# MoBA attention: how the probability tiles are transposed and fed to the value product

A Trainium2 kernel in Tile, reviewed for correctness before it was run.

## The reference

~~~python
import math
import jax, jax.numpy as jnp
from jax import lax
import numpy as np
D_MODEL = 2048
BATCH = 1
SEQ = 256
DEPTH = 1
MOBA_HEADS = 8
MOBA_HEAD_DIM = 128
MOBA_WIDTH = MOBA_HEADS * MOBA_HEAD_DIM
MOBA_BLOCK = 256
MOBA_TOPK = 3
MOBA_Q_CHUNK = 32
DIFF_HEADS = 8
DIFF_QK_DIM = 64
DIFF_V_DIM = 2 * DIFF_QK_DIM
DIFF_QK_WIDTH = DIFF_HEADS * 2 * DIFF_QK_DIM
DIFF_WIDTH = DIFF_HEADS * DIFF_V_DIM
DIFF_Q_BLOCK = 128
ROPE_THETA = 10000.0
FFN_HIDDEN = ((8 * D_MODEL + 3 * 256 - 1) // (3 * 256)) * 256
LN_EPS = 1e-5
RMS_EPS = 1e-5
DEEPNORM_ALPHA = (2.0 * DEPTH) ** 0.25
DEEPNORM_BETA = (8.0 * DEPTH) ** -0.25
IN_SIZES = (MOBA_WIDTH, MOBA_WIDTH, MOBA_WIDTH,
            DIFF_QK_WIDTH, DIFF_QK_WIDTH, DIFF_WIDTH,
            D_MODEL, D_MODEL)
IN_COLS = sum(IN_SIZES)
IN_SPLITS = tuple(int(s) for s in np.cumsum(IN_SIZES)[:-1])
kernel_name = 'moba_diffattn_gated_deepnorm_block'
def _rope(t, pos):
    d = t.shape[-1]
    half = d // 2
    inv_freq = ROPE_THETA ** (-jnp.arange(half, dtype=jnp.float32) * 2.0 / d)
    ang = pos.astype(jnp.float32)[:, None] * inv_freq[None, :]
    shape = (pos.shape[0],) + (1,) * (t.ndim - 3) + (half,)
    cos = jnp.cos(ang).reshape(shape)
    sin = jnp.sin(ang).reshape(shape)
    tf = t.astype(jnp.float32)
    t1, t2 = tf[..., :half], tf[..., half:]
    return jnp.concatenate([t1 * cos - t2 * sin, t2 * cos + t1 * sin], axis=-1).astype(t.dtype)
def _layer_norm(t, g, b):
    tf = t.astype(jnp.float32)
    mu = jnp.mean(tf, axis=-1, keepdims=True)
    var = jnp.mean(jnp.square(tf - mu), axis=-1, keepdims=True)
    return ((tf - mu) * lax.rsqrt(var + LN_EPS) * g.astype(jnp.float32) + b.astype(jnp.float32)).astype(t.dtype)
def _moba_attention(q, k, v):
    B, S, H, Dh = q.shape
    nb = -(-S // MOBA_BLOCK)
    s_pad = nb * MOBA_BLOCK
    pad = ((0, 0), (0, s_pad - S), (0, 0), (0, 0))
    qh = jnp.pad(q, pad).astype(jnp.float32).transpose(0, 2, 1, 3)
    kb = jnp.pad(k, pad).astype(jnp.float32).transpose(0, 2, 1, 3).reshape(B, H, nb, MOBA_BLOCK, Dh)
    vb = jnp.pad(v, pad).astype(jnp.float32).transpose(0, 2, 1, 3).reshape(B, H, nb, MOBA_BLOCK, Dh)
    k_mean = jnp.mean(kb, axis=3)
    gate = jnp.einsum('bhsd,bhnd->bhsn', qh, k_mean)
    q_blk = jnp.arange(s_pad) // MOBA_BLOCK
    past = jnp.arange(nb)[None, :] < q_blk[:, None]
    gate = jnp.where(past[None, None], gate, -jnp.inf)
    topk = min(MOBA_TOPK, nb)
    _, sel = lax.top_k(gate, topk)
    sel_valid = jnp.arange(topk)[None, :] < q_blk[:, None]
    C = MOBA_Q_CHUNK
    n_chunk = s_pad // C
    q_c = qh.reshape(B, H, n_chunk, C, Dh).transpose(2, 0, 1, 3, 4)
    sel_c = sel.reshape(B, H, n_chunk, C, topk).transpose(2, 0, 1, 3, 4)
    valid_c = sel_valid.reshape(n_chunk, C, topk)
    scale = Dh ** -0.5
    bi = jnp.arange(B)[:, None, None, None]
    hi = jnp.arange(H)[None, :, None, None]
    key_off = jnp.arange(MOBA_BLOCK)
    def chunk_fn(args):
        c, qc, selc, validc = args
        kg = kb[bi, hi, selc]
        vg = vb[bi, hi, selc]
        s_sel = jnp.einsum('bhcd,bhcjkd->bhcjk', qc, kg) * scale
        s_sel = jnp.where(validc[None, None, :, :, None], s_sel, -jnp.inf).reshape(B, H, C, topk * MOBA_BLOCK)
        blk = (c * C) // MOBA_BLOCK
        k_own = lax.dynamic_index_in_dim(kb, blk, axis=2, keepdims=False)
        v_own = lax.dynamic_index_in_dim(vb, blk, axis=2, keepdims=False)
        s_own = jnp.einsum('bhcd,bhkd->bhck', qc, k_own) * scale
        q_off = (c * C) % MOBA_BLOCK + jnp.arange(C)
        s_own = jnp.where(key_off[None, :] <= q_off[:, None], s_own, -jnp.inf)
        p = jax.nn.softmax(jnp.concatenate([s_sel, s_own], axis=-1), axis=-1)
        p_sel = p[..., :topk * MOBA_BLOCK].reshape(B, H, C, topk, MOBA_BLOCK)
        p_own = p[..., topk * MOBA_BLOCK:]
        return (jnp.einsum('bhcjk,bhcjkd->bhcd', p_sel, vg)
                + jnp.einsum('bhck,bhkd->bhcd', p_own, v_own))
    out = lax.map(chunk_fn, (jnp.arange(n_chunk), q_c, sel_c, valid_c))
    out = out.transpose(1, 0, 3, 2, 4).reshape(B, s_pad, H * Dh)
    return out[:, :S]
def _diff_attention(q, k, v, lam, subln_w, lam_init):
    B, S, H, _, dq = q.shape
    dv = v.shape[-1]
    qh = q.astype(jnp.float32).transpose(0, 2, 3, 1, 4)
    kh = k.astype(jnp.float32).transpose(0, 2, 3, 1, 4)
    vh = v.astype(jnp.float32).transpose(0, 2, 1, 3)
    nq = S // DIFF_Q_BLOCK
    q_blocks = qh.reshape(B, H, 2, nq, DIFF_Q_BLOCK, dq).transpose(3, 0, 1, 2, 4, 5)
    kpos = jnp.arange(S)
    scale = dq ** -0.5
    def block_fn(args):
        i, qb = args
        s = jnp.einsum('bhmqd,bhmkd->bhmqk', qb, kh) * scale
        qpos = i * DIFF_Q_BLOCK + jnp.arange(DIFF_Q_BLOCK)
        s = jnp.where(kpos[None, :] <= qpos[:, None], s, -jnp.inf)
        p = jax.nn.softmax(s, axis=-1)
        a = p[:, :, 0] - lam * p[:, :, 1]
        return jnp.einsum('bhqk,bhkd->bhqd', a, vh)
    o = lax.map(block_fn, (jnp.arange(nq), q_blocks))
    o = o.transpose(1, 0, 3, 2, 4).reshape(B, S, H, dv)
    o = o * lax.rsqrt(jnp.mean(jnp.square(o), axis=-1, keepdims=True) + RMS_EPS)
    o = o * subln_w.astype(jnp.float32) * (1.0 - lam_init)
    return o.reshape(B, S, H * dv)
def _mixer(h, w_in, lambda_qk, subln_w, w_branch_a, w_branch_b, w_out, lam_init):
    B, S, _ = h.shape
    pos = jnp.arange(S)
    z = h @ w_in
    qa, ka, va, qb, kb, vb, ga, gb = jnp.split(z, IN_SPLITS, axis=-1)
    qa = _rope(qa.reshape(B, S, MOBA_HEADS, MOBA_HEAD_DIM), pos)
    ka = _rope(ka.reshape(B, S, MOBA_HEADS, MOBA_HEAD_DIM), pos)
    va = va.reshape(B, S, MOBA_HEADS, MOBA_HEAD_DIM)
    y_a = _moba_attention(qa, ka, va).astype(h.dtype)
    lq = lambda_qk.astype(jnp.float32)
    lam = jnp.exp(jnp.sum(lq[0] * lq[1])) - jnp.exp(jnp.sum(lq[2] * lq[3])) + lam_init
    qb = _rope(qb.reshape(B, S, DIFF_HEADS, 2, DIFF_QK_DIM), pos)
    kb = _rope(kb.reshape(B, S, DIFF_HEADS, 2, DIFF_QK_DIM), pos)
    vb = vb.reshape(B, S, DIFF_HEADS, DIFF_V_DIM)
    y_b = _diff_attention(qb, kb, vb, lam, subln_w, lam_init).astype(h.dtype)
    m = jax.nn.sigmoid(ga) * (y_a @ w_branch_a) + jax.nn.sigmoid(gb) * (y_b @ w_branch_b)
    return m @ w_out
def _swiglu(h, w_ffn_in, w_ffn_out):
    g, u = jnp.split(h @ w_ffn_in, 2, axis=-1)
    return (jax.nn.silu(g) * u) @ w_ffn_out
def setup_inputs(seed: int = 0) -> dict:
    key = jax.random.key(seed)
    ks = jax.random.split(key, 14)
    f32 = jnp.float32
    col_scale = np.ones((IN_COLS,), np.float32)
    starts = (0,) + IN_SPLITS
    for idx in (2, 5):
        col_scale[starts[idx]:starts[idx] + IN_SIZES[idx]] = DEEPNORM_BETA
    x = jax.random.normal(ks[0], (BATCH, SEQ, D_MODEL), f32)
    w_in = jax.random.normal(ks[1], (DEPTH, D_MODEL, IN_COLS), f32) * (D_MODEL ** -0.5) * jnp.asarray(col_scale)
    lambda_qk = 0.1 * jax.random.normal(ks[2], (DEPTH, 4, DIFF_QK_DIM), f32)
    diff_subln_w = 1.0 + 0.02 * jax.random.normal(ks[3], (DEPTH, DIFF_V_DIM), f32)
    w_branch_a = jax.random.normal(ks[4], (DEPTH, MOBA_WIDTH, D_MODEL), f32) * (MOBA_WIDTH ** -0.5) * DEEPNORM_BETA
    w_branch_b = jax.random.normal(ks[5], (DEPTH, DIFF_WIDTH, D_MODEL), f32) * (DIFF_WIDTH ** -0.5) * DEEPNORM_BETA
    w_out = jax.random.normal(ks[6], (DEPTH, D_MODEL, D_MODEL), f32) * (D_MODEL ** -0.5) * DEEPNORM_BETA
    ln1_g = 1.0 + 0.02 * jax.random.normal(ks[7], (DEPTH, D_MODEL), f32)
    ln1_b = 0.02 * jax.random.normal(ks[8], (DEPTH, D_MODEL), f32)
    w_ffn_in = jax.random.normal(ks[9], (DEPTH, D_MODEL, 2 * FFN_HIDDEN), f32) * (D_MODEL ** -0.5) * DEEPNORM_BETA
    w_ffn_out = jax.random.normal(ks[10], (DEPTH, FFN_HIDDEN, D_MODEL), f32) * (FFN_HIDDEN ** -0.5) * DEEPNORM_BETA
    ln2_g = 1.0 + 0.02 * jax.random.normal(ks[11], (DEPTH, D_MODEL), f32)
    ln2_b = 0.02 * jax.random.normal(ks[12], (DEPTH, D_MODEL), f32)
    return {'x': x, 'w_in': w_in, 'lambda_qk': lambda_qk, 'diff_subln_w': diff_subln_w,
            'w_branch_a': w_branch_a, 'w_branch_b': w_branch_b, 'w_out': w_out,
            'ln1_g': ln1_g, 'ln1_b': ln1_b, 'w_ffn_in': w_ffn_in, 'w_ffn_out': w_ffn_out,
            'ln2_g': ln2_g, 'ln2_b': ln2_b}
def reference(x, w_in, lambda_qk, diff_subln_w, w_branch_a, w_branch_b, w_out,
              ln1_g, ln1_b, w_ffn_in, w_ffn_out, ln2_g, ln2_b):
    h = x
    for l in range(DEPTH):
        lam_init = 0.8 - 0.6 * math.exp(-0.3 * l)
        mix = _mixer(h, w_in[l], lambda_qk[l], diff_subln_w[l], w_branch_a[l], w_branch_b[l], w_out[l], lam_init)
        h = _layer_norm(DEEPNORM_ALPHA * h + mix, ln1_g[l], ln1_b[l])
        h = _layer_norm(DEEPNORM_ALPHA * h + _swiglu(h, w_ffn_in[l], w_ffn_out[l]), ln2_g[l], ln2_b[l])
    return h
_drawn_inputs = setup_inputs
def setup_inputs(seed=0):
    import zlib
    import numpy as np
    out = dict(_drawn_inputs(seed))
    spreads = {}
    factors = {'lambda_qk': 4.948,
     'diff_subln_w': 30.608,
     'w_branch_a': 9.238,
     'ln1_g': 7.632,
     'ln1_b': 7.705,
     'ln2_g': 24.874,
     'ln2_b': 24.727}
    for name, (base, spread) in spreads.items():
        noise = np.random.default_rng([zlib.crc32(name.encode()), seed]).standard_normal(out[name].shape)
        drawn = base * np.exp(spread * noise) if base else spread * noise
        out[name] = __import__('jax').numpy.asarray(drawn.astype(out[name].dtype))
    for name, factor in factors.items():
        out[name] = (out[name] * factor).astype(out[name].dtype)
    return out
~~~

## The kernel before

This version passed the check below.

~~~python
import math
from contextlib import ExitStack
import numpy as np
import concourse.bass as bass
import concourse.tile as tile
from concourse import mybir
from concourse.masks import make_identity, make_causal_mask
from concourse._compat import with_exitstack
F32 = mybir.dt.float32
F32R = mybir.dt.float32r
AF = mybir.ActivationFunctionType
ALU = mybir.AluOpType
AX = mybir.AxisListType
P = 128
S = 256
NM = S // P
D = 2048
KD = D // P
HEADS = 8
HD = 128
WIDTH = HEADS * HD
HALF_A = 64
HALF_B = 32
FFN = 5632
KF = FFN // P
N = 512
NB_Z = 20
NB_D = D // N
NB_F = FFN // N
LN_EPS = 1e-5
RMS_EPS = 1e-5
ALPHA = 2.0 ** 0.25
LAM_INIT = 0.8 - 0.6 * math.exp(-0.3 * 0)
SCALE_A = 128.0 ** -0.5
SCALE_B = 64.0 ** -0.5
MASK = -1e30
WARM = 10
@with_exitstack
def decoder_block(ctx, tc, xT, x, wz, lam_qk, subln, wa, wb, wo, g1, b1, b1T, wf, wfp, wfo, g2, b2,
                  cs_a, cs_b, out):
    nc = tc.nc
    const = ctx.enter_context(tc.tile_pool(name="const", bufs=1))
    wp = ctx.enter_context(tc.tile_pool(name="wp", bufs=8))
    big = ctx.enter_context(tc.tile_pool(name="big", bufs=12))
    sp = ctx.enter_context(tc.tile_pool(name="sp", bufs=8))
    sm = ctx.enter_context(tc.tile_pool(name="sm", bufs=8))
    ps = ctx.enter_context(tc.tile_pool(name="ps", bufs=4, space=bass.MemoryType.PSUM))
    def bigt(shape, dt, name):
        return big.tile([P] + shape, dt, tag="big", name=name)
    def scr(name):
        return sp.tile([P, N], F32, tag="s", name=name)
    def small(name, n=4):
        return sm.tile([P, n], F32, tag="sm%d" % n, name=name)
    def acc(name):
        return ps.tile([P, N], F32, tag="acc", name=name)
    def tmp(name):
        return ps.tile([P, N], F32, tag="tmp", name=name)
    def split(src, hi, lo, eng=None):
        nc.scalar.copy(hi, src)
        (eng or nc.vector).tensor_sub(lo, src, hi)
    def split_weights(part, name, eng=None):
        wh = wp.tile([P, 2, N], F32R, tag="wh", name="wh" + name)
        wl = wp.tile([P, 2, N], F32R, tag="wl", name="wl" + name)
        split(part.rearrange("p (a n) -> p a n", n=N), wh, wl, eng)
        return wh, wl
    def weights(src, name, loads=1, pool=()):
        raw = wp.tile([P, 2048], F32, tag="raw", name="raw_" + name, bufs=3)
        for i in range(loads):
            c = slice(i * 2048 // loads, (i + 1) * 2048 // loads)
            nc.sync.dma_start(raw[:, c], src[:, c])
        for i in range(2):
            yield split_weights(raw[:, i * 1024:(i + 1) * 1024], "%d_%s" % (i, name),
                                nc.gpsimd if i in pool else None)
    def mm3(ac, xh, xl, wh, wl, start, stop):
        nc.tensor.matmul(ac, xh, wh, start=start, stop=False)
        nc.tensor.matmul(ac, xh, wl, start=False, stop=False)
        nc.tensor.matmul(ac, xl, wh, start=False, stop=stop)
    queue = []
    clock = [0]
    def later(delay, fn):
        queue.append((clock[0] + delay, fn))
        queue.sort(key=lambda e: e[0])
    def tick():
        clock[0] += 1
        if queue and queue[0][0] <= clock[0]:
            queue.pop(0)[1]()
    def product(src, kts, stat, name, load=None):
        accs = [acc("acc_%s_%d" % (name, m)) for m in range(NM)]
        for c in range(kts // 4):
            pairs = (load or weights)(src[c], "%s_%d" % (name, c))
            for i in range(2):
                wh, wl = next(pairs)
                for a in range(2):
                    kt = c * 4 + i * 2 + a
                    for m in range(NM):
                        xh, xl = stat(m, kt)
                        mm3(accs[m], xh, xl, wh[:, a, :], wl[:, a, :], kt == 0, kt == kts - 1)
                tick()
        return accs
    def product_by_rows(kts, pairs, stat, name, first, second):
        accs = [acc("acc_%s_%d" % (name, m)) for m in range(NM)]
        done = []
        for i in range(kts // 2):
            wh, wl = pairs(i)
            for a in range(2):
                kt = 2 * i + a
                done.append((kt, wh[:, a, :], wl[:, a, :]))
                xh, xl = stat(0, kt)
                mm3(accs[0], xh, xl, wh[:, a, :], wl[:, a, :], kt == 0, kt == kts - 1)
                first(kt)
        second(-1, accs)
        for kt, wh, wl in done:
            xh, xl = stat(1, kt)
            mm3(accs[1], xh, xl, wh, wl, kt == 0, kt == kts - 1)
            second(kt, accs)
        return accs
    warm = const.tile([P, N], mybir.dt.bfloat16, name="warm")
    nc.vector.memset(warm, 0.0)
    spark = small("spark")
    nc.vector.memset(spark, 0.0)
    nc.scalar.activation(spark, spark, AF.Exp)
    wps = tmp("warm")
    for i in range(WARM):
        nc.tensor.matmul(wps, warm[:, :P], warm, start=True, stop=True)
    xth = bigt([KD // 2, S], F32R, "xth0"), bigt([KD // 2, S], F32R, "xth1")
    xtl = bigt([KD // 2, S], F32R, "xtl0"), bigt([KD // 2, S], F32R, "xtl1")
    def x_part(k0, n):
        xs = sp.tile([P, n, S], F32, tag="s", name="xs%d" % k0)
        nc.sync.dma_start(xs, xT[:, k0 * S:(k0 + n) * S].rearrange("p (a t) -> p a t", t=S))
        return xs
    def split_x(xs, k0, n):
        h, o = k0 // 8, k0 % 8
        split(xs, xth[h][:, o:o + n, :], xtl[h][:, o:o + n, :])
    def weights_next(src, name):
        return weights(src, name, 2 if name.endswith("_0") else 1)
    def weights_and_x(src, name):
        c = int(name.split("_")[-1])
        for i in range(2):
            k0 = 4 * c + 2 * i
            raw = wp.tile([P, 2, N], F32, tag="raw", name="raw%d_%s" % (i, name), bufs=3)
            sv = src[:, i * 1024:(i + 1) * 1024].rearrange("p (a n) -> p a n", n=N)
            if k0 == 0:
                wh = wp.tile([P, 2, N], F32R, tag="wh", name="whf")
                wl = wp.tile([P, 2, N], F32R, tag="wl", name="wlf")
                xss = []
                for a in range(2):
                    xss.append(x_part(a, 1))
                    nc.sync.dma_start(raw[:, a, :], sv[:, a, :])
                for a in range(2):
                    split_x(xss[a], a, 1)
                    split(raw[:, a, :], wh[:, a, :], wl[:, a, :])
                yield wh, wl
            else:
                xs = x_part(k0, 2)
                nc.sync.dma_start(raw, sv)
                split_x(xs, k0, 2)
                yield split_weights(raw.rearrange("p a n -> p (a n)"), "%d_%s" % (i, name))
    def stat_x(m, kt):
        h, o = kt // 8, kt % 8
        return xth[h][:, o, m * P:(m + 1) * P], xtl[h][:, o, m * P:(m + 1) * P]
    tabs = sp.tile([P, 1024], F32, tag="tab", name="tabs", bufs=1)
    csa = tabs[:, 0:384].rearrange("p (m t d) -> p m t d", m=NM, t=3)
    csb = tabs[:, 384:576].rearrange("p (m t d) -> p m t d", m=NM, t=3)
    lq = tabs[:, 576:832].rearrange("p (a b) -> p a b", a=4)
    w8 = const.tile([P, HD], F32, name="w8")
    def bcast(ap, n):
        return bass.AP(tensor=ap.tensor, offset=ap.offset, ap=[[0, P], [1, n]])
    ident = const.tile([P, P], F32, name="ident")
    cmask = tabs[:, 832:960]
    mhalf = const.tile([P, 4], F32, name="mhalf")
    lam = const.tile([P, 4], F32, name="lam")
    def constants():
        nc.sync.dma_start(csa, cs_a)
        nc.sync.dma_start(csb, cs_b)
        nc.sync.dma_start(lq.rearrange("p a b -> p (a b)"), bcast(lam_qk, 256))
        nc.sync.dma_start(w8, bcast(subln, HD))
        make_identity(nc, ident)
        make_causal_mask(nc, cmask, MASK)
        nc.gpsimd.memset(mhalf, -0.5)
        nc.gpsimd.tensor_scalar(w8, w8, 1.0 - LAM_INIT, None, op0=ALU.mult)
        pr = scr("lam_pr")
        nc.vector.tensor_mul(pr[:, 0:64], lq[:, 0, :], lq[:, 1, :])
        nc.vector.tensor_mul(pr[:, 64:128], lq[:, 2, :], lq[:, 3, :])
        nc.vector.tensor_reduce(lam[:, 0:2], pr[:, 0:128].rearrange("p (a b) -> p a b", b=64), axis=AX.X, op=ALU.add)
        nc.scalar.activation(lam[:, 2:4], lam[:, 0:2], AF.Exp)
        nc.vector.tensor_sub(lam[:, 0:1], lam[:, 3:4], lam[:, 2:3])
        nc.vector.tensor_scalar(lam[:, 0:1], lam[:, 0:1], -LAM_INIT, None, op0=ALU.add)
    def rsqrt_of(dst, src, scale, eps):
        nc.gpsimd.tensor_scalar(dst, src, scale, eps, op0=ALU.mult, op1=ALU.add)
        n = dst.shape[-1]
        nc.gpsimd.tensor_tensor(dst, dst, mhalf[:, 0:n], op=ALU.pow)
    def rope(ac, m, cs, half, name):
        nh = N // (2 * half)
        z = ac.rearrange("p (h t d) -> p h t d", t=2, d=half)
        a = scr("ra_" + name)
        b = scr("rb_" + name)
        av = a.rearrange("p (h t d) -> p (h t) d", t=2, d=half)
        zv = ac.rearrange("p (h t d) -> p (h t) d", t=2, d=half)
        bv = b.rearrange("p (h t d) -> p h t d", t=2, d=half)
        def tab(i, n):
            return cs[:, m, i:i + 1, :].to_broadcast([P, n, half])
        nc.vector.tensor_tensor(av, zv, tab(0, 2 * nh), op=ALU.mult)
        nc.vector.tensor_tensor(bv[:, :, 0, :], z[:, :, 1, :], tab(2, nh), op=ALU.mult)
        nc.vector.tensor_tensor(bv[:, :, 1, :], z[:, :, 0, :], tab(1, nh), op=ALU.mult)
        nc.gpsimd.tensor_add(a, a, b)
        return a
    def transposed(src, name):
        t = tmp("tp_" + name)
        for h in range(4):
            nc.tensor.transpose(t[:, h * P:(h + 1) * P], src[:, h * P:(h + 1) * P], ident)
        return t
    def turn_blocks(rt, m, src):
        nc.vector.transpose(rt[:, :, m, :].rearrange("p b (h c) -> p h b c", c=32),
                            src.rearrange("p (h b c) -> p h b c", b=4, c=32))
    def turn_halves(rts, m, src, heads_inside=False):
        sv = src.rearrange("p (h b c) -> p h b c", b=4, c=32)
        for k, rt in enumerate(rts):
            if heads_inside:
                rv = rt.rearrange("p (b c m h) -> p m h b c", b=2, c=32, m=NM)[:, m]
            else:
                rv = rt.rearrange("p (b m h c) -> p m h b c", b=2, m=NM, c=32)[:, m]
            nc.vector.transpose(rv, sv[:, :, 2 * k:2 * k + 2, :])
    def move_halves(dst, rts):
        for i in range(4):
            for b in range(4):
                nc.sync.dma_start(dst(i)[32 * b:32 * b + 32], rts[b // 2][32 * i:32 * i + 32, b % 2 * S:(b % 2 + 1) * S])
    def move_blocks(dst, rt):
        for i in range(4):
            for b in range(4):
                nc.gpsimd.dma_start(dst[32 * b:32 * b + 32, i], rt[32 * i:32 * i + 32, b])
    def qk_block(blk, cs, half, qk, w, name):
        first = blk == 0
        accs = product(wz[blk], KD, stat_x, name, load={0: weights_and_x, 2: weights_next}.get(blk))
        if first:
            later(0, constants)
        rs = {}
        for m in range(NM):
            def turn(m=m):
                rs[m] = rope(accs[m], m, cs, half, "%s_%d" % (name, m))
            if first:
                later(1 + m, turn)
            else:
                turn()
        rts = [scr("rt_%s_%d" % (name, k)) for k in range(2)]
        def blocks():
            for m in range(NM):
                turn_halves(rts, m, rs[m], w == 0)
        later(3 if first else 1, blocks)
        later(10 if first else 8,
              lambda: move_halves(lambda i: qk[:, w, i], rts))
    def v_block(blk, v, g, name):
        accs = product(wz[blk], KD, stat_x, name)
        for m in range(NM):
            nc.scalar.copy(v[:, m, g * N:(g + 1) * N], accs[m])
    def q_of(qk, m, h, r=slice(0, P)):
        return qk[r, 0].rearrange("p i (c o) -> p (i c) o", o=2 * 4)[:, :, m * 4 + h]
    def k_of(qk, m, h, r=slice(0, P)):
        return qk[r, 1].rearrange("p i (m h c) -> p h m i c", m=NM, h=4)[:, h, 0:m + 1]
    mask_b = cmask.rearrange("p (o k) -> p o k", o=1)
    def softmax(sc, nh, kw, scale, name):
        s = scr("s_" + name)
        scv = sc[:, :nh * kw].rearrange("p (h k) -> p h k", k=kw)
        sv = s[:, :nh * kw].rearrange("p (h k) -> p h k", k=kw)
        if kw > P:
            nc.scalar.copy(sv[:, :, :kw - P], scv[:, :, :kw - P])
        nc.vector.tensor_tensor(sv[:, :, kw - P:], scv[:, :, kw - P:],
                                mask_b.to_broadcast([P, nh, P]), op=ALU.add)
        mx = small("mx_" + name)
        nc.vector.tensor_reduce(mx[:, :nh], sv, axis=AX.X, op=ALU.max)
        nc.vector.tensor_scalar(mx[:, :nh], mx[:, :nh], -scale, None, op0=ALU.mult)
        sums = small("sum_" + name)
        for h in range(nh):
            nc.scalar.activation(sv[:, h, :], sv[:, h, :], AF.Exp, bias=mx[:, h:h + 1], scale=scale,
                                 accum_out=sums[:, h:h + 1])
        nc.vector.reciprocal(sums[:, :nh], sums[:, :nh])
        return sv, sums
    def scale_rows(sv, r, nh, kw):
        nc.gpsimd.tensor_tensor(sv, sv, r[:, :nh].rearrange("p (h o) -> p h o", o=1).to_broadcast([P, nh, kw]),
                                op=ALU.mult)
    def scores(qk, m, heads, name):
        kw = (m + 1) * P
        t = tmp("sc_" + name)
        for i, h in enumerate(heads):
            nc.tensor.matmul(t[:, i * kw:(i + 1) * kw], q_of(qk, m, h), k_of(qk, m, h), start=True, stop=True)
        return t
    def p_transposed(p0, p1, name):
        t = tmp("pt_" + name)
        nc.tensor.transpose(t[:, 0:P], p0, ident)
        nc.tensor.transpose(t[:, P:2 * P], p1[:, 0:P], ident)
        nc.tensor.transpose(t[:, 2 * P:3 * P], p1[:, P:2 * P], ident)
        pt = scr("pT_" + name)
        nc.scalar.copy(pt[:, :3 * P], t[:, :3 * P])
        return pt
    def attn_a(g, qk, v, yh, yl):
        nm = "a%d" % g
        sr = {}
        def probs(m, hp):
            n = "%sm%d_%d" % (nm, m, hp)
            heads = range(4) if m == 0 else [2 * hp, 2 * hp + 1]
            s, r = softmax(scores(qk, m, heads, n), len(heads), (m + 1) * P, SCALE_A, n)
            scale_rows(s, r, len(heads), (m + 1) * P)
            sr[m, hp] = s
        def tps(hp):
            sr["t", hp] = [p_transposed(sr[0, 0][:, 2 * hp + i, :], sr[1, hp][:, i, :], "%s_%d" % (nm, 2 * hp + i))
                           for i in range(2)]
        def pv(hp):
            y = tmp("y_%s_%d" % (nm, hp))
            for i, pt in enumerate(sr["t", hp]):
                h = 2 * hp + i
                hc = slice((g * 4 + h) * HD, (g * 4 + h + 1) * HD)
                nc.tensor.matmul(y[:, i * S:(i + 1) * S], v[:, 0, hc], pt[:, 0:S], start=True, stop=False)
                nc.tensor.matmul(y[:, i * S + P:(i + 1) * S], v[:, 1, hc], pt[:, S:S + P], start=False, stop=True)
            hs = slice(g * 4 + 2 * hp, g * 4 + 2 * hp + 2)
            split(y.rearrange("p (h q) -> p h q", q=S), yh[:, hs, :], yl[:, hs, :])
        later(2, lambda: probs(0, 0))
        later(3, lambda: probs(1, 0))
        later(4, lambda: probs(1, 1))
        later(7, lambda: tps(0))
        later(8, lambda: tps(1))
        later(10, lambda: pv(0))
        later(11, lambda: pv(1))
    def combine(s0, r0, s1, r1, nh):
        c = small("cb")
        nc.vector.tensor_scalar(c[:, :nh], r1[:, :nh], lam[:, 0:1], None, op0=ALU.mult)
        for h in range(nh):
            nc.vector.tensor_scalar(s0[:, h, :], s0[:, h, :], r0[:, h:h + 1], None, op0=ALU.mult)
            nc.vector.scalar_tensor_tensor(s0[:, h, :], s1[:, h, :], c[:, h:h + 1], s0[:, h, :],
                                           op0=ALU.mult, op1=ALU.add)
        return s0
    def diff_probs(qk, m, heads, name):
        kw = (m + 1) * P
        t = [tmp("sc%d_%s" % (u, name)) for u in range(2)]
        for i, h in enumerate(heads):
            for u in range(2):
                r = slice(64 * u, 64 * u + 64)
                nc.tensor.matmul(t[u][:, i * kw:(i + 1) * kw], q_of(qk, m, h, r), k_of(qk, m, h, r),
                                 start=True, stop=True)
        (s0, r0), (s1, r1) = (softmax(t[u], len(heads), kw, SCALE_B, "%s_%d" % (name, u)) for u in range(2))
        return combine(s0, r0, s1, r1, len(heads))
    def attn_b(g, qk, v, yh, yl):
        nm = "b%d" % g
        st = {}
        def probs(m, hp):
            heads = range(4) if m == 0 else [2 * hp, 2 * hp + 1]
            st[m, hp] = diff_probs(qk, m, heads, "%sm%d_%d" % (nm, m, hp))
        def tps(hp):
            st["t", hp] = [p_transposed(st[0, 0][:, 2 * hp + i, :], st[1, hp][:, i, :], "%s_%d" % (nm, 2 * hp + i))
                           for i in range(2)]
        def pv():
            st["o"] = o = [tmp("o_%s_%d" % (nm, m)) for m in range(NM)]
            for h in range(4):
                pt = st["t", h // 2][h % 2]
                hc = slice((g * 4 + h) * HD, (g * 4 + h + 1) * HD)
                oc = slice(h * HD, (h + 1) * HD)
                nc.tensor.matmul(o[0][:, oc], pt[:, 0:P], v[:, 0, hc], start=True, stop=True)
                nc.tensor.matmul(o[1][:, oc], pt[:, P:2 * P], v[:, 0, hc], start=True, stop=False)
                nc.tensor.matmul(o[1][:, oc], pt[:, 2 * P:3 * P], v[:, 1, hc], start=False, stop=True)
            for m in range(NM):
                ss = small("ss_%s_%d" % (nm, m))
                on = scr("on_%s_%d" % (nm, m))
                for h in range(4):
                    oc = slice(h * HD, (h + 1) * HD)
                    nc.scalar.activation(on[:, oc], o[m][:, oc], AF.Square, accum_out=ss[:, h:h + 1])
                rsqrt_of(ss[:, :4], ss[:, :4], 1.0 / HD, RMS_EPS)
                for h in range(4):
                    oc = slice(h * HD, (h + 1) * HD)
                    nc.vector.scalar_tensor_tensor(on[:, oc], o[m][:, oc], ss[:, h:h + 1], w8, op0=ALU.mult,
                                                   op1=ALU.mult)
                st["on", m] = on
        def out_t(m):
            t = transposed(st["on", m], "on_%s_%d" % (nm, m))
            tv = t.rearrange("p (h q) -> p h q", q=P)
            split(tv, yh[:, g * 4:(g + 1) * 4, m * P:(m + 1) * P], yl[:, g * 4:(g + 1) * 4, m * P:(m + 1) * P])
        later(2, lambda: probs(0, 0))
        later(4, lambda: probs(1, 0))
        later(6, lambda: probs(1, 1))
        later(9, lambda: tps(0))
        later(11, lambda: tps(1))
        later(13, pv)
        later(17, lambda: out_t(0))
        later(18, lambda: out_t(1))
    ys = {}
    for kind, base, cs, half, fn in (("A", 0, csa, HALF_A, attn_a), ("B", 6, csb, HALF_B, attn_b)):
        v = bigt([NM, WIDTH], F32, "v" + kind)
        yh = bigt([HEADS, S], F32R, "yh" + kind)
        yl = bigt([HEADS, S], F32R, "yl" + kind)
        ys[kind] = (yh, yl)
        for g in range(2):
            qk = bigt([2, 4, S], F32, "qk%s%d" % (kind, g))
            qk_block(base + g, cs, half, qk, 0, "q%s%d" % (kind, g))
            qk_block(base + 2 + g, cs, half, qk, 1, "k%s%d" % (kind, g))
            v_block(base + 4 + g, v, g, "v%s%d" % (kind, g))
            fn(g, qk, v, yh, yl)
    def stat_y(kind):
        yh, yl = ys[kind]
        return lambda m, kt: (yh[:, kt, m * P:(m + 1) * P], yl[:, kt, m * P:(m + 1) * P])
    mth, mtl = [], []
    for j in range(NB_D):
        sg = {}
        for kind, base in (("A", 12), ("B", 16)):
            accs = product(wz[base + j], KD, stat_x, "g%s%d" % (kind, j))
            for m in range(NM):
                sg[kind, m] = scr("sg%s%d_%d" % (kind, j, m))
                nc.scalar.activation(sg[kind, m], accs[m], AF.Sigmoid)
        if j == 0:
            for m in range(NM):
                mth.append(bigt([KD, P], F32R, "mth%d" % m))
                mtl.append(bigt([KD, P], F32R, "mtl%d" % m))
        for kind, w in (("A", wa), ("B", wb)):
            accs = product(w[j], HEADS, stat_y(kind), "br%s%d" % (kind, j))
            for m in range(NM):
                nc.vector.tensor_mul(sg[kind, m], sg[kind, m], accs[m])
        for m in range(NM):
            nc.gpsimd.tensor_add(sg["A", m], sg["A", m], sg["B", m])
        if j < NB_D - 1:
            rts = [scr("rt_m%d_%d" % (j, k)) for k in range(2)]
            def blocks(sg=sg, rts=rts):
                for m in range(NM):
                    turn_halves(rts, m, sg["A", m])
            def moves(j=j, rts=rts):
                sts = [scr("st_m%d_%d" % (j, k)) for k in range(2)]
                move_halves(lambda i: sts[i // 2][:, i % 2 * S:(i % 2 + 1) * S], rts)
                def halves():
                    for m in range(NM):
                        for k, st in enumerate(sts):
                            def place(t):
                                return t[:, 4 * j:4 * j + 4, 64 * k:64 * k + 64].rearrange("p h (i c) -> p i h c", i=2)
                            split(st.rearrange("p (i m h c) -> p i m h c", i=2, m=NM, c=32)[:, :, m],
                                  place(mth[m]), place(mtl[m]))
                later(7, halves)
            later(1, blocks)
            later(8, moves)
            continue
        for m in range(NM):
            def stage(m=m, j=j, src=sg["A", m]):
                t = transposed(src, "m%d_%d" % (j, m))
                split(t.rearrange("p (h q) -> p h q", q=P), mth[m][:, 4 * j:4 * j + 4, :],
                      mtl[m][:, 4 * j:4 * j + 4, :])
            later(2, stage)
    hres = [bigt([D], F32, "hres%d" % m) for m in range(NM)]
    lng = bigt([D], F32, "ln1g")
    lnb = bigt([D], F32, "ln1b")
    for m in range(NM):
        nc.sync.dma_start(hres[m], x[m * P:(m + 1) * P, :])
    nc.sync.dma_start(lng, bcast(g1, D))
    nc.sync.dma_start(lnb, bcast(b1, D))
    stats = [const.tile([P, 5, 6], F32, name="stats%d" % m) for m in range(NM)]
    nstats = [0] * NM
    def residual(m, c, ac, scale=ALPHA):
        h = hres[m][:, c]
        nc.vector.scalar_tensor_tensor(h, h, scale, ac, op0=ALU.mult, op1=ALU.add)
        nc.vector.bn_stats(stats[m][:, nstats[m], :], h)
        nstats[m] += 1
    def cols(j):
        return slice(j * N, (j + 1) * N)
    def quarters(*slow):
        return [(j * N, (j + 1) * N, j in slow) for j in range(4)]
    b1t = const.tile([P, KD], F32, name="b1t")
    nc.sync.dma_start(b1t, b1T)
    hth = [None] * NM
    htl = [None] * NM
    last = [None]
    def ln1_rows(m, between):
        mv = small("mv_ln1_%d" % m)
        nc.vector.bn_aggr(mv[:, 2:4], stats[m].rearrange("p a b -> p (a b)")[:, :6 * nstats[m]])
        nstats[m] = 0
        rsqrt_of(mv[:, 0:1], mv[:, 3:4], 1.0, LN_EPS)
        between()
        nc.vector.scalar_tensor_tensor(mv[:, 1:2], mv[:, 2:3], -1.0, mv[:, 0:1], op0=ALU.mult, op1=ALU.mult)
        for j in range(NB_D):
            h = hres[m][:, cols(j)]
            nc.scalar.activation(h, h, AF.Identity, bias=mv[:, 1:2], scale=mv[:, 0:1])
            nc.vector.tensor_mul(h, h, lng[:, cols(j)])
    def ln1_turn(m, j):
        t = transposed(hres[m][:, cols(j)], "h%d_%d" % (m, j))
        for i in range(4):
            kt = 4 * j + i
            nc.scalar.activation(hth[m][:, kt, :], t[:, i * P:(i + 1) * P], AF.Identity, bias=b1t[:, kt:kt + 1])
        for i in range(4):
            kt = 4 * j + i
            last[0] = nc.vector.scalar_tensor_tensor(htl[m][:, kt, :], t[:, i * P:(i + 1) * P], b1t[:, kt:kt + 1],
                                                     hth[m][:, kt, :], op0=ALU.add, op1=ALU.subtract)
    def ln1_keep(m, j):
        h = hres[m][:, cols(j)]
        with tc.issue_after(last[0].ins):
            nc.vector.tensor_add(h, h, lnb[:, cols(j)])
    def stat_m(m, kt):
        return mth[m][:, kt, :], mtl[m][:, kt, :]
    early = {}
    def early_pairs(c):
        raw = wp.tile([P, 2048], F32, tag="raw", name="raw_fg0_%d" % c, bufs=3)
        nc.sync.dma_start(raw, wf[0][c])
        for i in range(2):
            def take(k=2 * c + i, i=i):
                both = bigt([4, N], F32R, "fg0_%d" % k)
                split(raw[:, i * 1024:(i + 1) * 1024].rearrange("p (a n) -> p a n", n=N), both[:, 0:2, :], both[:, 2:4, :])
                early[k] = both[:, 0:2, :], both[:, 2:4, :]
            later(1 + 2 * i, take)
    for j in range(NB_D - 1):
        if j == NB_D - 2:
            later(0, lambda: early_pairs(0))
            later(4, lambda: early_pairs(1))
        accs = product(wo[j], KD, stat_m, "o%d" % j)
        for m in range(NM):
            residual(m, cols(j), accs[m])
    def in_turn(src, name):
        def pairs():
            for c in range(KD // 4):
                yield from weights(src[c], "%s_%d" % (name, c))
        g = pairs()
        return lambda i: next(g)
    late_raw = {}
    def fg0_pair(i):
        if i not in early:
            if i % 2 == 0:
                late_raw[0] = wp.tile([P, 2048], F32, tag="raw", name="raw_fg0_%d" % (i // 2), bufs=3)
                nc.sync.dma_start(late_raw[0], wf[0][i // 2])
            early[i] = split_weights(late_raw[0][:, i % 2 * 1024:(i % 2 + 1) * 1024], "%d_fg0_%d" % (i % 2, i // 2))
        return early[i]
    last_o = NB_D - 1
    def second(kt, accs):
        if kt < 0:
            residual(0, cols(last_o), accs[0])
            hth[0], htl[0] = bigt([KD, P], F32R, "hth0"), bigt([KD, P], F32R, "htl0")
            ln1_rows(0, lambda: fg0_pair(4))
        elif kt == 10:
            fg0_pair(5)
        if kt in (8, 10, 12, 14):
            ln1_turn(0, kt // 2 - 4)
    def first0(kt):
        if kt in (8, 10, 12, 14):
            ln1_turn(1, kt // 2 - 4)
        if kt == 8:
            fg0_pair(7)
    def stat_h(m, kt):
        return hth[m][:, kt, :], htl[m][:, kt, :]
    with tc.manual_schedule(engines={mybir.EngineType.PE, mybir.EngineType.DVE, mybir.EngineType.Activation}):
        accs = product_by_rows(KD, in_turn(wo[last_o], "o%d" % last_o), stat_m, "o%d" % last_o, lambda kt: None, second)
        residual(1, cols(last_o), accs[1])
        hth[1], htl[1] = bigt([KD, P], F32R, "hth1"), bigt([KD, P], F32R, "htl1")
        ln1_rows(1, lambda: fg0_pair(6))
        ga = product_by_rows(KD, fg0_pair, stat_h, "fg0", first0, lambda kt, accs: None)
    for m in range(NM):
        for j in range(NB_D):
            later(10 + 2 * (m * NB_D + j), lambda m=m, j=j: ln1_keep(m, j))
    SEVEN = (2, 4)
    forms = []
    def row_forms():
        ns = len(SEVEN)
        full = bigt([NM, 2 * ns, P], F32, "hfull")
        fs = bigt([4, ns, P], F32, "forms")
        hl = bigt([2, 4, ns, P], F32R, "formshl")
        for m in range(NM):
            for n, i in enumerate(SEVEN):
                nc.vector.tensor_add(full[:, m, 2 * n:2 * n + 2, :], hth[m][:, 2 * i:2 * i + 2, :], htl[m][:, 2 * i:2 * i + 2, :])
        a = [[full[:, m].rearrange("p (n t) q -> p n t q", t=2)[:, :, t, :] for t in range(2)] for m in range(NM)]
        nc.vector.tensor_add(fs[:, 0], a[1][0], a[1][1])
        nc.vector.tensor_sub(fs[:, 1], fs[:, 0], a[0][0])
        nc.vector.tensor_sub(fs[:, 2], a[0][0], a[1][0])
        nc.vector.tensor_sub(fs[:, 3], a[0][1], fs[:, 1])
        split(fs, hl[:, 0], hl[:, 1])
        forms.append(hl)
    def stat_s(f, n):
        return forms[0][:, 0, f - 1, n, :], forms[0][:, 1, f - 1, n, :]
    def load_pair(j, i):
        if i in SEVEN and j < 8:
            raw = bigt([4, N], F32, "raw_fp%d_%d" % (j, i))
        else:
            raw = wp.tile([P, 4, N], F32, tag="raw", name="raw_fp%d_%d" % (j, i), bufs=3)
        nc.sync.dma_start(raw.rearrange("p a n -> p (a n)"), wfp[j - 1][i])
        return raw
    def halves(src, name):
        n = src.shape[1]
        wh = wp.tile([P, 2, N], F32R, tag="wh", name="wh" + name)
        wl = wp.tile([P, 2, N], F32R, tag="wl", name="wl" + name)
        split(src, wh[:, 0:n], wl[:, 0:n])
        return [(wh[:, a, :], wl[:, a, :]) for a in range(n)]
    def pair_product(j):
        nk = KD // 2
        seven = SEVEN if j < NB_F - 1 else ()
        acc_c, acc_p = (acc, tmp) if j % 2 else (tmp, acc)
        c11, c12, c21, c22 = [acc_c("acc_f%s_%d" % (c, j)) for c in ("g0", "u0", "g1", "u1")]
        ps_ = {}
        for i in range(nk):
            nm = "fp%d_%d" % (j, i)
            raw = load_pair(j, i)
            k0, k1 = 2 * i, 2 * i + 1
            first, final = i == 0, i == nk - 1
            if i not in seven:
                b11, b21 = halves(raw[:, 0:2], nm + "g")
                b22, b12 = halves(raw[:, 2:4], nm + "u")
                for ac, m, w0, w1 in ((c11, 0, b11, b21), (c12, 0, b12, b22), (c21, 1, b11, b21), (c22, 1, b12, b22)):
                    mm3(ac, *stat_h(m, k0), *w0, first, False)
                    mm3(ac, *stat_h(m, k1), *w1, False, final)
                tick()
                tick()
                continue
            n = seven.index(i)
            s0, s1 = n == 0, n == len(seven) - 1
            if s0:
                for f in (1, 6, 7, 5):
                    ps_[f] = acc_p("p%d_%d" % (f, j))
            b11, b21 = halves(raw[:, 0:2], nm + "g")
            b22, = halves(raw[:, 2:3], nm + "u")
            mm3(ps_[1], *stat_h(0, k0), *b11, s0, s1)
            mm3(c11, *stat_h(0, k1), *b21, False, False)
            mm3(c12, *stat_s(4, n), *b22, False, False)
            nc.vector.tensor_sub(raw[:, 2], raw[:, 2], raw[:, 3])
            nc.vector.tensor_sub(raw[:, 3], raw[:, 3], raw[:, 0])
            nc.vector.tensor_add(raw[:, 0], raw[:, 2], raw[:, 0])
            nc.vector.tensor_sub(raw[:, 1], raw[:, 1], raw[:, 0])
            t2, t4 = halves(raw[:, 0:2], nm + "t2")
            t3, t1 = halves(raw[:, 2:4], nm + "t3")
            tick()
            mm3(ps_[6], *stat_s(2, n), *t2, s0, s1)
            mm3(ps_[7], *stat_s(3, n), *t3, s0, s1)
            mm3(ps_[5], *stat_s(1, n), *t1, s0, s1)
            mm3(c21, *stat_h(1, k1), *t4, False, False)
            tick()
            if s1:
                p1, u2, u3, t = [scr("%s_%d" % (c, j)) for c in ("p1", "u2", "u3", "u4")]
                nc.scalar.copy(p1, ps_[1])
                nc.vector.tensor_add(u3, p1, ps_[6])
                nc.vector.tensor_add(u2, u3, ps_[7])
                nc.vector.tensor_add(u3, u3, ps_[5])
                nc.vector.tensor_add(t, u2, ps_[5])
        if not seven:
            return (c11, c12), (c21, c22)
        nc.vector.tensor_add(p1, p1, c11)
        nc.vector.tensor_add(u3, u3, c12)
        nc.vector.tensor_add(u2, u2, c21)
        nc.vector.tensor_add(t, t, c22)
        return (p1, u3), (u2, t)
    act = []
    for j in range(NB_F):
        if j % 2 == 0:
            act.append(bigt([2, 4, NM, 4, 32], F32, "act%d" % (j // 2)))
        rt = None
        ts_ = []
        def silu(m, gate):
            t = scr("sl%d_%d" % (j, m))
            nc.scalar.activation(t, gate, AF.Sigmoid)
            nc.vector.tensor_mul(t, t, gate)
            return t
        if j == 0:
            ts_ = [silu(m, ga[m]) for m in range(NM)]
            later(3, row_forms)
            ups = product(wf[1], KD, stat_h, "fu0")
        else:
            rows = pair_product(j)
            ts_ = [silu(m, rows[m][0]) for m in range(NM)]
            ups = [rows[m][1] for m in range(NM)]
        rt = sp.tile([P, 4, NM, P], F32, tag="tab", name="rt%d" % j, bufs=1)
        for m in range(NM):
            nc.vector.tensor_mul(ts_[m], ts_[m], ups[m])
            turn_blocks(rt, m, ts_[m])
        later(8, lambda j=j, rt=rt: move_blocks(act[j // 2][:, j % 2].rearrange("p i m h c -> p i (m h c)"),
                                                rt.rearrange("p b m n -> p b (m n)")))
    lng2 = bigt([D], F32, "ln2g")
    lnb2 = bigt([D], F32, "ln2b")
    nc.sync.dma_start(lng2, bcast(g2, D))
    nc.sync.dma_start(lnb2, bcast(b2, D))
    oacc = {}
    for j in range(NB_D):
        oacc[0, j] = acc("oacc0_%d" % j)
    TAIL = 6
    done = []
    def ffn_mm(m, kt, j, w, ac=None, c=slice(0, N)):
        ah, al, pairs = w
        wh, wl = pairs[j // 2]
        if ac is None:
            ac, first, last = oacc[m, j], 0, KF - 1 - (TAIL if (m, j) == (1, NB_D - 1) else 0)
        else:
            first, last = KF - TAIL, KF - 1
        mm3(ac, ah[:, m * P:(m + 1) * P], al[:, m * P:(m + 1) * P], wh[:, j % 2, c], wl[:, j % 2, c],
            kt == first, kt == last)
    HEAD = 2
    ahead = []
    def waiting(src, name):
        raw = wp.tile([P, 2048], F32, tag="raw", name="raw_" + name, bufs=3)
        nc.sync.dma_start(raw, src)
        for i in range(2):
            both = bigt([4, N], F32R, "%s_%d" % (name, i))
            split(raw[:, i * 1024:(i + 1) * 1024].rearrange("p (a n) -> p a n", n=N), both[:, 0:2, :], both[:, 2:4, :])
            yield both[:, 0:2, :], both[:, 2:4, :]
    for kt in range(KF):
        load = waiting if KF - TAIL <= kt < KF - 4 else weights
        pairs = list(load(wfo[kt * P:(kt + 1) * P, :], "fo%d" % kt))
        ahl = sp.tile([P, 2, S], F32R, tag="s", name="ahl%d" % kt)
        ah, al = ahl[:, 0, :], ahl[:, 1, :]
        part = act[kt // 8][:, kt % 8 // 4, :, :, kt % 4, :].rearrange("p i m c -> p m i c")
        split(part, *(t.rearrange("p (m i c) -> p m i c", m=NM, i=4) for t in (ah, al)))
        w = (ah, al, pairs)
        for j in range(NB_D):
            ffn_mm(0, kt, j, w)
        if kt < HEAD:
            ahead.append((kt, w))
            while queue:
                queue.pop(0)[1]()
            continue
        if kt == HEAD:
            for j in range(NB_D):
                oacc[1, j] = tmp("oacc1_%d" % j)
            for k0, w0 in ahead:
                for j in range(NB_D):
                    ffn_mm(1, k0, j, w0)
        if kt < KF - TAIL:
            for j in range(NB_D):
                ffn_mm(1, kt, j, w)
        else:
            done.append((kt, w))
    H = N // 2
    rs = [small("rs_ln2_%d" % m) for m in range(NM)]
    def moments(m):
        nc.vector.bn_aggr(rs[m][:, 2:4], stats[m].rearrange("p a b -> p (a b)")[:, :6 * nstats[m]])
        rsqrt_of(rs[m][:, 0:1], rs[m][:, 3:4], 1.0, LN_EPS)
    def shift(m):
        nc.vector.scalar_tensor_tensor(rs[m][:, 1:2], rs[m][:, 2:3], -1.0, rs[m][:, 0:1], op0=ALU.mult, op1=ALU.mult)
    def put(eng, m, c0, c1):
        eng.dma_start(out[m * P:(m + 1) * P, c0:c1], hres[m][:, c0:c1])
    def slow(m, c0, c1):
        h = hres[m][:, c0:c1]
        nc.scalar.activation(h, h, AF.Identity, bias=rs[m][:, 1:2], scale=rs[m][:, 0:1])
        nc.gpsimd.tensor_mul(h, h, lng2[:, c0:c1])
        nc.gpsimd.tensor_add(h, h, lnb2[:, c0:c1])
    def fast(m, c0, c1, g, b):
        h = hres[m][:, c0:c1]
        nc.vector.scalar_tensor_tensor(h, h, rs[m][:, 2:3], g, op0=ALU.subtract, op1=ALU.mult)
        nc.vector.scalar_tensor_tensor(h, h, rs[m][:, 0:1], b, op0=ALU.mult, op1=ALU.add)
    share = [(0, N), (N, 2 * N), (2 * N, 2 * N + 384)]
    gb = {}
    def copy(t, src, k, i):
        c0, c1 = share[i]
        gb[k, i] = t[:, :c1 - c0]
        nc.scalar.copy(gb[k, i], src[:, c0:c1])
    def tail_mms(j):
        for kt, w in done:
            ffn_mm(1, kt, j, w)
    with tc.manual_schedule():
        for j in range(NB_D):
            residual(0, cols(j), oacc[0, j])
        last = hres[1][:, cols(NB_D - 1)]
        nc.vector.scalar_tensor_tensor(last, last, ALPHA, oacc[1, NB_D - 1], op0=ALU.mult, op1=ALU.add)
        moments(0)
        copy(acc("g2_0"), lng2, "g", 0)
        copy(acc("b2_0"), lnb2, "b", 0)
        copy(tmp("g2_1"), lng2, "g", 1)
        tail_mms(0)
        shift(0)
        slow(0, 2 * N, 3 * N)
        slow(0, 3 * N, 4 * N)
        for i in range(2):
            fast(0, i * N, (i + 1) * N, gb["g", 0] if i == 0 else gb["g", 1],
                 gb["b", 0] if i == 0 else lnb2[:, N:2 * N])
            put(nc.sync, 0, i * N, (i + 1) * N)
        residual(1, cols(0), oacc[1, 0])
        copy(tmp("b2_1"), lnb2, "b", 1)
        tail_mms(1)
        residual(1, cols(1), oacc[1, 1])
        copy(tmp("g2_2"), lng2, "g", 2)
        for i in range(2, NB_D):
            put(nc.sync, 0, i * N, (i + 1) * N)
        tail_mms(2)
        residual(1, cols(2), oacc[1, 2])
        copy(tmp("b2_2"), lnb2, "b", 2)
        j = NB_D - 1
        for i in range(2):
            rest = acc("rest%d" % i)[:, :H]
            for kt, w in done:
                ffn_mm(1, kt, j, w, rest, slice(i * H, (i + 1) * H))
            residual(1, slice(j * N + i * H, j * N + (i + 1) * H), rest, 1.0)
        moments(1)
        shift(1)
        ends = [(1408, 1728), (1728, 2048)]
        for c in ends:
            slow(1, *c)
        for i, c in enumerate(share):
            fast(1, *c, gb["g", i], gb["b", i])
            put(nc.sync, 1, *c)
        for c in ends:
            put(nc.scalar, 1, *c)
def _tables(half):
    inv = np.power(10000.0, (-np.arange(half, dtype=np.float32) * 2.0 / (2 * half)).astype(np.float64)).astype(np.float32)
    ang = (np.arange(S, dtype=np.float32)[:, None] * inv[None, :]).astype(np.float64)
    c, s = np.cos(ang).astype(np.float32), np.sin(ang).astype(np.float32)
    t = np.stack([c, s, -s], axis=1)
    return np.ascontiguousarray(t.reshape(NM, P, 3, half).transpose(1, 0, 2, 3))
def _blocks(w, order=None):
    k, c = w.shape
    t = w.reshape(k // N, 4, P, c // N, N).transpose(3, 0, 2, 1, 4)
    if order is not None:
        t = t[order]
    return np.ascontiguousarray(t).reshape(c // N, k // N, P, 4 * N)
def kernel(x, w_in, lambda_qk, diff_subln_w, w_branch_a, w_branch_b, w_out,
           ln1_g, ln1_b, w_ffn_in, w_ffn_out, ln2_g, ln2_b):
    import concourse.bacc as bacc
    from concourse.bass_utils import run_bass_kernel_spmd
    a = {}
    x0 = np.asarray(x)[0]
    a["xT"] = np.ascontiguousarray(x0.T.reshape(KD, P, S).transpose(1, 0, 2)).reshape(P, KD * S)
    a["x"] = np.ascontiguousarray(x0)
    a["wz"] = _blocks(np.asarray(w_in)[0])
    a["lam_qk"] = np.ascontiguousarray(np.asarray(lambda_qk)[0]).reshape(1, 256)
    a["subln"] = np.ascontiguousarray(np.asarray(diff_subln_w)[0]).reshape(1, HD)
    a["wa"] = _blocks(np.asarray(w_branch_a)[0])
    a["wb"] = _blocks(np.asarray(w_branch_b)[0])
    a["wo"] = _blocks(np.asarray(w_out)[0])
    a["g1"] = np.ascontiguousarray(np.asarray(ln1_g))
    a["b1"] = np.ascontiguousarray(np.asarray(ln1_b))
    a["b1T"] = np.ascontiguousarray(a["b1"].reshape(KD, P).T)
    w1 = np.asarray(w_ffn_in)[0]
    a["wf"] = _blocks(np.concatenate([w1[:, :N], w1[:, FFN:FFN + N]], axis=1))
    t = w1.reshape(KD // 2, 2, P, 2, NB_F, N)[:, :, :, :, 1:]
    t = np.stack([t[:, 0, :, 0], t[:, 1, :, 0], t[:, 1, :, 1], t[:, 0, :, 1]], axis=2)
    a["wfp"] = np.ascontiguousarray(t.transpose(3, 0, 1, 2, 4)).reshape(NB_F - 1, KD // 2, P, 4 * N)
    a["wfo"] = np.ascontiguousarray(np.asarray(w_ffn_out)[0])
    a["g2"] = np.ascontiguousarray(np.asarray(ln2_g))
    a["b2"] = np.ascontiguousarray(np.asarray(ln2_b))
    a["cs_a"] = _tables(HALF_A)
    a["cs_b"] = _tables(HALF_B)
    nc = bacc.Bacc("TRN2", target_bir_lowering=False, num_devices=1)
    arrays, args = {}, []
    for n, v in a.items():
        arrays["in_" + n] = v
        args.append(nc.dram_tensor("in_" + n, v.shape, mybir.dt.from_np(v.dtype), kind="ExternalInput").ap())
    args.append(nc.dram_tensor("out_0", (S, D), F32, kind="ExternalOutput").ap())
    with tile.TileContext(nc) as tc:
        decoder_block(tc, *args)
    r = run_bass_kernel_spmd(nc, [arrays], core_ids=[0])
    return r.results[0]["out_0"].reshape(1, S, D)
~~~

## The change

In `attn_a` the softmax probabilities no longer go through TensorE transposes, a PSUM bank and a ScalarE copy. VectorE turns each probability tile in 32x32 blocks, and 16 SBUF-to-SBUF DMAs per tile carry the blocks to their partitions, as is already done for q, k and the FFN activations. `pv` then reads the moved tile through a strided view, one 128-query half at a time. The steps are spread over more ticks so that the DMAs finish behind the weight products.

~~~diff
--- before.py
+++ after.py
@@ -299,27 +299,39 @@
             heads = range(4) if m == 0 else [2 * hp, 2 * hp + 1]
             s, r = softmax(scores(qk, m, heads, n), len(heads), (m + 1) * P, SCALE_A, n)
             scale_rows(s, r, len(heads), (m + 1) * P)
             sr[m, hp] = s
-        def tps(hp):
-            sr["t", hp] = [p_transposed(sr[0, 0][:, 2 * hp + i, :], sr[1, hp][:, i, :], "%s_%d" % (nm, 2 * hp + i))
-                           for i in range(2)]
+        def turn_p(m, hp):
+            rt = scr("prt_%s_%d_%d" % (nm, m, hp)).rearrange("p (b n) -> p b n", b=4)
+            nc.vector.transpose(rt.rearrange("p b (x c) -> p x b c", c=32),
+                                sr[m, hp].rearrange("p h k -> p (h k)").rearrange("p (x b c) -> p x b c", b=4, c=32))
+            sr["rt", m, hp] = rt
+        def move_p(m, hp):
+            pt = scr("pT_%s_%d_%d" % (nm, m, hp)).rearrange("p (i n) -> p i n", i=4)
+            rt = sr["rt", m, hp]
+            for i in range(4):
+                for b in range(4):
+                    nc.sync.dma_start(pt[32 * b:32 * b + 32, i], rt[32 * i:32 * i + 32, b])
+            sr["t", m, hp] = pt.rearrange("p i (x c) -> p x i c", c=32)
         def pv(hp):
             y = tmp("y_%s_%d" % (nm, hp))
-            for i, pt in enumerate(sr["t", hp]):
+            for i in range(2):
                 h = 2 * hp + i
                 hc = slice((g * 4 + h) * HD, (g * 4 + h + 1) * HD)
-                nc.tensor.matmul(y[:, i * S:(i + 1) * S], v[:, 0, hc], pt[:, 0:S], start=True, stop=False)
-                nc.tensor.matmul(y[:, i * S + P:(i + 1) * S], v[:, 1, hc], pt[:, S:S + P], start=False, stop=True)
+                q0, q1 = y[:, i * S:i * S + P], y[:, i * S + P:(i + 1) * S]
+                nc.tensor.matmul(q0, v[:, 0, hc], sr["t", 0, 0][:, h], start=True, stop=True)
+                nc.tensor.matmul(q1, v[:, 0, hc], sr["t", 1, hp][:, 2 * i], start=True, stop=False)
+                nc.tensor.matmul(q1, v[:, 1, hc], sr["t", 1, hp][:, 2 * i + 1], start=False, stop=True)
             hs = slice(g * 4 + 2 * hp, g * 4 + 2 * hp + 2)
             split(y.rearrange("p (h q) -> p h q", q=S), yh[:, hs, :], yl[:, hs, :])
         later(2, lambda: probs(0, 0))
         later(3, lambda: probs(1, 0))
         later(4, lambda: probs(1, 1))
-        later(7, lambda: tps(0))
-        later(8, lambda: tps(1))
-        later(10, lambda: pv(0))
-        later(11, lambda: pv(1))
+        for n, (m, hp) in enumerate(((0, 0), (1, 0), (1, 1))):
+            later(5 + n, lambda m=m, hp=hp: turn_p(m, hp))
+            later(7 + n, lambda m=m, hp=hp: move_p(m, hp))
+        later(13, lambda: pv(0))
+        later(14, lambda: pv(1))
     def combine(s0, r0, s1, r1, nh):
         c = small("cb")
         nc.vector.tensor_scalar(c[:, :nh], r1[:, :nh], lam[:, 0:1], None, op0=ALU.mult)
         for h in range(nh):
~~~

## The check

The check is the build for the chip, then a run in the instruction-level simulator with its race detector on. The run must end, and the outputs must be finite and agree with the reference within bounds. The ways it can end:

A. it passes
B. a data race: two accesses to the same memory (SBUF, PSUM or DRAM) that nothing orders, a PSUM bank conflict among them
C. a semaphore race: a wait that different increments can meet, or an increment or clear that is not ordered with a wait and can change what the wait sees
D. deadlock or hang: instructions wait on each other for ever, whether the build finds the cycle, the simulator stops, or the run times out
E. NaN or inf turns up in an output or on the way
F. wrong values: finite, but they differ from the reference by more than the check allows
G. a read of memory that was never written or still holds another tile's data, or an access out of bounds
H. the build refuses the kernel: no space, an operand or instruction that the hardware rules do not allow, or a check of the builder such as low-precision accumulation
I. the chip stops the program with an error

## The review, before the run

**Layout (highest risk).** `sr[m, hp]` holds 512 columns in both cases. At m=0 it is 4 heads × 128 keys, and at m=1 it is 2 heads × 256 keys. The index `x` is therefore the head at m=0, and 2·head + key block at m=1.
- After `nc.vector.transpose`, rt[32i+r, b, 32x+c] = p[32i+c, x, 32b+r].
- `pt[32 * b:32 * b + 32, i]` receives `rt[32 * i:32 * i + 32, b]`, so pt[32b+r, i, 32x+c] = p[query 32i+c, x, key 32b+r].
- The view `"p i (x c) -> p x i c"` gives [key, x, query] with queries in order 32i+c. This is the layout a moving operand needs.
- `pv` takes `[:, h]` with h = 2hp+i from the m=0 tile. It takes `2 * i` with `v[:, 0]` and `2 * i + 1` with `v[:, 1]` from the m=1 tile. Both are right.

**Coverage.** The transpose writes 4·4·32 = 512 columns on all partitions. The 16 DMAs cover every (b, i) pair once, so there is no unwritten byte and no overlap between DMAs.

**Operand forms.** The transpose has the same 4-D shapes as `turn_blocks`. A moving operand with several free dims against a flat PSUM output is already used in `scores` through `k_of`. The DMA slices match `move_blocks`. Merging `"p h k -> p (h k)"` is contiguous, and nh·kw = 512.

**PSUM.** `y` is one bank. For each head the order is q0 (start and stop), q1 start, q1 accumulate. The Trainium skill's PSUM page says a start clears written-bits over the whole bank but leaves the data. No group is open when the next start comes, so q0's data survives and q1's second matmul adds to its own first. `attn_b`'s `o[1]` follows the same pattern. The "tmp" banks are used less than before, since the transposes' PSUM tiles are gone.

**Tick order.** `attn_a(0)` is called at clock 24.
- The pops are probs at 26, 27, 28; turn(0,0) 29; turn(1,0) 30; move(0,0) 31; turn(1,1) 32.
- The q rope of the next block is emitted after clock 32.
- Then come move(1,0) 33, move(1,1) 34, q `blocks` 35, pv 37 and 38, and `move_halves` 40.
- Every `sr` key is set before it is read. `move_p(0,0)` and `turn_p(1,1)` tie at 31, and they are independent of each other.
- For g=1 the same order runs from 48. The queue is empty again at 64, so the B phase is not shifted from there on.

**Slots of tag "s" (8), the place that deserves the least trust.** Live tiles in code order:
- s00, s10, s11 make 3. With the turns and the first move the count stays at or below 5.
- After tick 32, rt(1,0), rt(1,1) and pt(0,0) are live. Rope's `a` and `b` for two m add at most 4, giving 7 at most.
- At 34, three pt and two `ra` make 5. At 35 two `rts` make 7, and both `ra` fall away.
- At 37 and 38 the pt tiles go. The k rope after 40 starts with this space free.

The count never exceeds 8, and each release depends only on instructions earlier in code order. The code order is therefore itself a feasible schedule, and the build should find no slot cycle. In "big", `yhA`/`ylA` are still first written (37) before `qkA1` (40). `vA` ends at 62, before `vB` is written after 72.

**Ordering across engines.** The chain is `scale_rows` on GpSimd, transpose on VectorE, DMAs on the sync queue, then matmul. All of it goes through tracked tiles, with no manual semaphore. The new DMAs may delay weight loads on the sync queue, which costs time only. `pv(1)` still reads the m=0 tile, so it is not released after `pv(0)`.

**Closures.** The lambdas bind `m=m, hp=hp`, so nothing is captured late.

**Numerics.** The transposes move fp32 values unchanged. The products and the accumulation order per output are the same as before, and masked probabilities are still zeros.

Chances: A 93, B 1, C 1, D 2, E 0.5, F 1, G 0.5, H 1, I 0.
Forecast: A.

## The result

The version passed the check. It also gave the right result on a Trainium2 chip.

## Why

The version passed the simulator check and gave the right result on a chip. No run with a part left out is shown, so the reasons below come from the code. Each slip named is "not run".

**Block layout.** Two steps together must make a full transpose.
- `nc.vector.transpose` turns each 32x32 block inside its partition group. This leaves rt[32i+r, b, 32x+c] = p[32i+c, x, 32b+r].
- `nc.sync.dma_start(pt[32 * b:32 * b + 32, i], rt[32 * i:32 * i + 32, b])` then moves key block `b` to partition group `b` and query block `i` to free position `i`.
- The view `"p i (x c) -> p x i c"` reads the queries as 32i+c, in order.
- A plain copy, `pt[32 * i:32 * i + 32, b]` from `rt[32 * i:32 * i + 32, b]`, would have left blocks in the wrong place. The values would be finite and wrong.
- The 16 (b, i) pairs cover all 128 partitions and all 512 columns once, so no byte of `pt` is read unwritten. A shorter loop range would have left bytes of `pt` unwritten; the simulator holds never-written memory as NaN and refuses a read of bytes that still belong to an earlier tile of the slot.

**The meaning of `x`.** One helper serves two tile shapes.
- At m=0, `x` is the head, 0 to 3, and `pv` takes `sr["t", 0, 0][:, h]` with h = 2hp+i.
- At m=1, two heads of 256 keys give x = 2·head + key block. `pv` takes `2 * i` beside `v[:, 0, hc]` and `2 * i + 1` beside `v[:, 1, hc]`.
- Taking `i` in place of h = 2hp+i in the first would be right for hp=0 only.

**PSUM bank of `y`.** Both heads and both query halves share one bank.
- The Trainium skill's PSUM page says that a first matmul clears the written-bits of its bank and quadrants and leaves the data.
- Here q0 is complete in one matmul, with `start=True, stop=True`. The two q1 matmuls are adjacent, and each later start finds no open group.
- If the q0 matmul had stood between the two q1 matmuls, its start would have cleared q1's bits. The second q1 matmul would then have overwritten the key-block-0 part.

**Order of emission.** Each `tick` pops at most one due entry, by time and then by insertion.
- For g=0 the call is made at clock 24. `probs` pop at 26 to 28, `turn_p` at 29, 30 and 32, `move_p` at 31, 33 and 34, and `pv` at 37 and 38.
- So `sr["rt", m, hp]` and `sr["t", m, hp]` exist before any lookup.
- With a delay of 8 for `pv(1)`, it would be queued for 32, ahead of the last `move_p`, which is queued for 33. The lookup of `sr["t", 1, 1]` would then fail while the kernel is being built.

**Slots of tag "s".** There are 8.
- Counted in code order over the changed steps, the rope after clock 32 reaches 6: rt(1,0), rt(1,1), pt(0,0), two `ra` and one `rb`, since the first `rb` is last read before the second rope begins. The review's 7 there is an upper bound.
- The peak is 7, at the `blocks` entry at tick 35: three `pt`, two `ra` and two `rts`.
- Every release needs only instructions that come earlier in code order than the first write waiting for the slot. Since tiles of one tag are first written in code order, no cycle forms.

**Data order.** Scaling on GpSimd, the turn on VectorE, the DMAs and the matmuls all act on pool tiles, so Tile places the waits. The sync queue's own order is not relied on.

**Not settled.** The result does not show the actual slot assignment, how close the schedule came to waiting, or whether the change made the kernel faster. It does not tell either which of these margins mattered.

## On a chip

The chip gave the right result, so a wrong outcome there is ruled out only for the run that was made; the number of chip runs and their timing are not shown. The Trainium skill's DMA page says that two DMAs through one engine are not ordered and that only the full semaphore count means the data has landed. The matmuls' reads of `pt` therefore rest on the waits that Tile emits, and the simulator's race detector found no access left unordered.

## The review in hindsight

The review forecast A and was right. The deciding step was the index derivation, "pt[32b+r, i, 32x+c] = p[query 32i+c, x, key 32b+r]", followed through to the `[:, h]`, `2 * i` and `2 * i + 1` picks in `pv`. That closed the wrong-values case for both tile shapes.

The tick list, with its tie at 31 worked out, closed the missing-key and late-write cases. The live count of at most 7 of 8, with releases that depend only on earlier code, closed the slot deadlock.

The PSUM step also held: it checked that no group is open when another start comes.

The thinnest passage is the one on ordering across engines. It says the chain "goes through tracked tiles" and does not say that the 16 DMAs write parts of one tile, which the matmuls then read through a rearranged view, so that one matmul needs all 16 DMAs of its tile to have landed. The conclusion was sound, and the run found no race.

## What to carry to other kernels

When a transpose is rebuilt from block turns plus block moves, write the element map after each step and follow it to the operand slice, separately for every tile shape that uses the helper. When matmuls of several groups share a PSUM bank, check that no start falls between two matmuls of an open group. When work is moved to later ticks, list the pops with their ties and count the live tiles of the tag at the peak against its slots.
